# A change to a kernel

A Trainium2 kernel in Tile. Each change is traced through the code before it is run; then its result is given, and at the end why.

## The inputs

From the reference program:

~~~python
D_MODEL = 1024
BATCH = 1
SEQ = 512
DEPTH = 1
GRID_W = 64
CTX_LEN = 256
ATTN_HEADS = 8
ATTN_KV_HEADS = 2
ATTN_HEAD_DIM = 64
ATTN_WINDOW = 128
ATTN_BLOCK = 128
ROPE_BASE = 10000.0
ROPE_PAIRS = ATTN_HEAD_DIM // 4
DN_HEADS = 4
DN_HEAD_DIM = 128
DN_CONV = 5
DN_CHUNK = 64
PEER_HEADS = 8
PEER_KEYS = 128
PEER_EXPERTS = PEER_KEYS * PEER_KEYS
PEER_KEY_DIM = 128
PEER_KEY_HALF = PEER_KEY_DIM // 2
PEER_TOPK = 16
PEER_BLOCK = 128
RMS_EPS = 1e-6
L2_EPS = 1e-6
ATTN_Q = ATTN_HEADS * ATTN_HEAD_DIM
ATTN_KV = ATTN_KV_HEADS * ATTN_HEAD_DIM
DN_WIDTH = DN_HEADS * DN_HEAD_DIM
IN_SPLITS = (ATTN_Q, ATTN_KV, ATTN_KV, 3 * DN_WIDTH, DN_WIDTH, DN_HEADS, DN_HEADS, DN_HEADS, DN_HEADS, 2 * D_MODEL)
IN_COLS = sum(IN_SPLITS)
F32 = jnp.float32
kernel_name = 'hybrid_diffusion_swa_deltanet_peer'
_drawn_inputs = setup_inputs
def setup_inputs(seed: int = 0) -> dict:
    key = jax.random.key(seed)
    ks = jax.random.split(key, 26)
    D = D_MODEL
    L = DEPTH
    nrm = lambda k, shape, scale: jax.random.normal(k, shape, F32) * scale
    def a_log(k):
        return jnp.log(jax.random.uniform(k, (L, DN_HEADS), F32, 1.0, 16.0))
    def dt_bias(k):
        dt = jnp.exp(jax.random.uniform(k, (L, DN_HEADS), F32, math.log(1e-3), math.log(1e-1)))
        return dt + jnp.log(-jnp.expm1(-dt))
    return {
        'x': nrm(ks[0], (BATCH, SEQ, D), 1.0),
        'c': nrm(ks[1], (BATCH, D), 1.0),
        'ctx': nrm(ks[2], (BATCH, CTX_LEN, D), 1.0),
        'c_ctx': nrm(ks[3], (D,), 1.0),
        'w_ada': nrm(ks[4], (L, D, 6 * D), 0.5 * D ** -0.5),
        'b_ada': nrm(ks[5], (L, 6 * D), 0.01),
        'norm_mix': 1.0 + nrm(ks[6], (L, D), 0.01),
        'norm_ffn': 1.0 + nrm(ks[7], (L, D), 0.01),
        'w_in': nrm(ks[8], (L, D, IN_COLS), D ** -0.5),
        'b_gate': nrm(ks[9], (L, 2 * D), 0.01),
        'attn_sink': nrm(ks[10], (L, ATTN_HEADS), 0.5),
        'dn_conv': nrm(ks[11], (L, DN_CONV, 3 * DN_WIDTH), DN_CONV ** -0.5),
        'dn_a_log_f': a_log(ks[12]),
        'dn_dt_bias_f': dt_bias(ks[13]),
        'dn_a_log_b': a_log(ks[14]),
        'dn_dt_bias_b': dt_bias(ks[15]),
        'dn_norm': 1.0 + nrm(ks[16], (L, DN_HEAD_DIM), 0.01),
        'w_br_attn': nrm(ks[17], (L, ATTN_Q, D), ATTN_Q ** -0.5),
        'w_br_dn': nrm(ks[18], (L, DN_WIDTH, D), DN_WIDTH ** -0.5),
        'w_out': nrm(ks[19], (L, D, D), D ** -0.5),
        'peer_wq': nrm(ks[20], (L, D, PEER_HEADS * PEER_KEY_DIM), D ** -0.5),
        'peer_keys': nrm(ks[21], (L, PEER_HEADS, 2, PEER_KEYS, PEER_KEY_HALF), PEER_KEY_HALF ** -0.5),
        'peer_u': nrm(ks[22], (L, PEER_EXPERTS, D), D ** -0.5),
        'peer_v': nrm(ks[23], (L, PEER_EXPERTS, D), PEER_HEADS ** -0.5),
        'final_norm': 1.0 + nrm(ks[24], (D,), 0.01),
    }
def setup_inputs(seed=0):
    import zlib
    import numpy as np
    out = dict(_drawn_inputs(seed))
    spreads = {}
    factors = {'ctx': 3.492,
     'b_ada': 6.116,
     'norm_mix': 8.0,
     'norm_ffn': 64.0,
     'b_gate': 36.795,
     'attn_sink': 8.0,
     'dn_a_log_f': 4.188,
     'dn_dt_bias_f': 2.874,
     'dn_dt_bias_b': 57.973,
     'dn_norm': 39.514,
     'final_norm': 31.562,
     'dn_a_log_b': 8.0}
    for name, (base, spread) in spreads.items():
        noise = np.random.default_rng([zlib.crc32(name.encode()), seed]).standard_normal(out[name].shape)
        drawn = base * np.exp(spread * noise) if base else spread * noise
        out[name] = jnp.asarray(drawn.astype(out[name].dtype))
    for name, factor in factors.items():
        out[name] = (out[name] * factor).astype(out[name].dtype)
    return out
~~~

## The kernel

This version passes the check below. Parts that the changes do not touch are left out, as marked.

~~~python
import math
from contextlib import ExitStack
import numpy as np
import concourse.bass as bass
import concourse.tile as tile
from concourse import mybir
from concourse._compat import with_exitstack
F32 = mybir.dt.float32
F32R = mybir.dt.float32r
BF = mybir.dt.bfloat16
I32 = mybir.dt.int32
U32 = mybir.dt.uint32
AF = mybir.ActivationFunctionType
ALU = mybir.AluOpType
AX = mybir.AxisListType
PSUM = bass.MemoryType.PSUM
P = 128
D = 1024
KC = D // P
SEQ = 512
CTX = 256
NTB = (SEQ + CTX) // P
NLB = SEQ // P
T = SEQ + CTX
EPS = 1e-6
BIG = 1e30
HEADS = 8
KEYS = 128
TOPK = 16
STAIR = [16, 8, 5, 4, 3, 2, 2, 2]
NCAND = sum(STAIR) + 8
GMIN = -200.0
ATT_STEPS = 3
GATE_EVERY = 3
GU, TK, GM, GV = 1.6, 2.2, 1.3, 1.2
QA, KA, QD, KD, VD, ZD, AB, GATE = 0, 512, 768, 1280, 1792, 2304, 2816, 2832
C_ID, C_TF, C_TB, C_IOTA = 0, 1, 2, 3
LEVELS = [16, 32, 64]
C_BD = 4
C_LV = 5
C_ROT = C_LV + len(LEVELS)
NCONST = C_ROT + 1
BASE = 16
def consts_np():
    i = np.arange(P)
    blocks = [np.eye(P)]
    blocks.append((i[:, None] <= i[None, :]) * 1.0)
    blocks.append((i[:, None] >= i[None, :]) * 1.0)
    blocks.append(np.broadcast_to(i[None, :] * 1.0, (P, P)))
    blocks.append((i[:, None] // BASE == i[None, :] // BASE) * 1.0)
    for s in LEVELS:
        same2 = (i[:, None] // (2 * s)) == (i[None, :] // (2 * s))
        diff = (i[:, None] // s) != (i[None, :] // s)
        blocks.append((same2 & diff) * 1.0)
    rot = np.zeros((P, P))
    for b in range(0, P, 32):
        for j in range(16):
            rot[b + 16 + j, b + j] = -1.0
            rot[b + j, b + 16 + j] = 1.0
    blocks.append(rot)
    return np.ascontiguousarray(np.concatenate(blocks, 1), dtype=np.float32)
def rope_np():
    inv = (np.float32(10000.0) ** (-np.arange(16, dtype=np.float32) / np.float32(16))).astype(np.float32)
    t = np.arange(SEQ)
    out = np.zeros((P, 2, SEQ), np.float32)
    for ch in range(P):
        pos = (t // 64, t % 64)[(ch % 64) // 32]
        ang = pos.astype(np.float32) * inv[ch % 16]
        out[ch, 0] = np.cos(ang)
        out[ch, 1] = np.sin(ang)
    return out
def bc(ap, parts, n):
    return bass.AP(tensor=ap.tensor, offset=ap.offset, ap=[[0, parts], [1, n]])
@with_exitstack
def body(ctx: ExitStack, tc: tile.TileContext, I, out, dbg=lambda *a: None):
    nc = tc.nc
    V, S, G, PE, SP = nc.vector, nc.scalar, nc.gpsimd, nc.tensor, nc.sync
    cp = ctx.enter_context(tc.tile_pool(name="cp", bufs=1))
    def const(shape, name, dt=F32):
        return cp.tile(shape, dt, name=name, tag=name)
    dram = ctx.enter_context(tc.tile_pool(name="dram", bufs=1, space=bass.MemoryType.DRAM))
    wp = ctx.enter_context(tc.tile_pool(name="wp", bufs=1))
    mp = ctx.enter_context(tc.tile_pool(name="mp", bufs=1))
    mq_cm = tc.tile_pool(name="mq", bufs=1)
    mq = mq_cm.__enter__()
    def mqt(shape, name, dt=F32, tag=None):
        return mq.tile(shape, dt, name=name, tag=tag or name)
    mh_cm = tc.tile_pool(name="mh", bufs=1)
    mh = mh_cm.__enter__()
    ods = mp.tile([P, 2, 4, SEQ], F32, name="ods", tag="ods")
    od = ods[:, 0].rearrange("p l (h f) -> p l h f", f=P)
    mid = mp.tile([P, 8, SEQ], F32, name="mid", tag="oT")
    def raw_tile():
        return wp.tile([P, D], F32, name="w_raw", tag="w_raw", bufs=4)
    def split(raw, lo_eng=None, view=lambda a: a):
        hi = wp.tile([P, D], F32R, name="w_hi", tag="w_hi", bufs=3)
        lo = wp.tile([P, D], F32R, name="w_lo", tag="w_lo", bufs=3)
        S.copy(hi, raw)
        (lo_eng or G).tensor_tensor(lo, raw, hi.bitcast(F32), op=ALU.subtract)
        return hi, lo
    def mm3(o, lh, ll, rh, rl, start, stop):
        PE.matmul(o, lh, rh, start=start, stop=False)
        PE.matmul(o, lh, rl, start=False, stop=False)
        PE.matmul(o, ll, rh, start=False, stop=stop)
    ph1 = ExitStack()
    m1 = ph1.enter_context(tc.tile_pool(name="m1", bufs=1))
    ma = ph1.enter_context(tc.tile_pool(name="ma", bufs=1))
    cv = ph1.enter_context(tc.tile_pool(name="cv", bufs=1))
    ps = ph1.enter_context(tc.tile_pool(name="ps1", bufs=1, space=PSUM))
    def psum(tag="a", name="pt"):
        return ps.tile([P, 512], F32, name=name, tag=tag, bufs={"a": 4, "s": 3, "o": 1}[tag])
    vrows = cv.tile([96, P], F32, name="vrows")
    cst = const([P, NCONST, P], "cst")
    ci = I["consts"].rearrange("p (n f) -> p n f", f=P)
    r = 0
# ... lines 116 to 121 left out
    nvr = r
    SP.dma_start(cst[:, 0:1], ci[:, 0:1])
    ident = cst[:, C_ID]
    iota = cst[:, C_IOTA]
    xs3 = [mqt([P, 3, D], "x3", tag=t) for t in ("ktm", "vtm")]
    xs = [xs3[i // 3][:, i % 3] for i in range(NTB)]
    wada = []
    def load_wada():
        half, k = divmod(len(wada), KC)
        w = raw_tile()
        SP.dma_start(w, I["w_ada"][0, k * P:(k + 1) * P, half * 1024:(half + 1) * 1024])
        wada.append(w)
    load_wada()
    for tb in range(NTB):
        src = I["ctx"][0, tb * P:(tb + 1) * P] if tb < 2 else I["x"][0, (tb - 2) * P:(tb - 1) * P]
        SP.dma_start(xs[tb], src)
        if tb % 2 and len(wada) < 4:
            load_wada()
    SP.dma_start(cst[:, 1:], ci[:, 1:])
    crows = cv.tile([60, P], F32, name="crows")
    ropet = cv.tile([P, 2, SEQ], F32, name="ropet")
# ... lines 143 to 145 left out
    pt = psum()
# ... lines 147 to 152 left out
    def vc(nm):
        a, b = vofs[nm]
        return vcol[:, a:b]
    scol = const([P, KC, 2], "scol")
    S.activation(scol.rearrange("p k j -> p j k"), vcol[:, 0:16].rearrange("p (j k) -> p j k", j=2), AF.Silu)
    ssum = const([P, NTB], "ssum")
    for tb in range(NTB):
        junk = cv.tile([P, D], F32, name="junk", tag="junk", bufs=1)
        S.activation(junk, xs[tb], AF.Square, accum_out=ssum[:, tb:tb + 1])
    V.tensor_scalar(ssum, ssum, 1.0 / D, EPS, op0=ALU.mult, op1=ALU.add)
    S.activation(ssum, ssum, AF.Sqrt)
    V.reciprocal(ssum, ssum)
    for tb in range(NTB):
        V.tensor_scalar(xs[tb], xs[tb], ssum[:, tb:tb + 1], None, op0=ALU.mult)
    xT = [mqt([P, KC, 256], "xT", tag="qT"), ma.tile([P, KC, 256], F32, name="xT", tag="qTa"),
          ods[:, 1].rearrange("p c f -> p (c f)").rearrange("p (k f) -> p k f", k=KC)]
    n = 0
    for k in range(KC):
        for i in range(3):
# ... lines 172 to 174 left out
            for j in range(2):
                PE.transpose(pt[:, o + j * P:o + (j + 1) * P], xs[2 * i + j][:, k * P:(k + 1) * P], ident)
            (S.copy if n % 2 else V.tensor_copy)(xT[i][:, k], pt[:, o:o + 256])
            n += 1
    acol = const([P, 2, 16], "acol")
    pa_ = psum()
    i = 0
    for half in range(2):
        pts = [psum() for _ in range(2)]
        for k in range(KC):
            if i >= len(wada):
                load_wada()
            w = wada[i]
# ... lines 188 to 190 left out
        arow = cv.tile([2, D], F32, name="arow", tag="junk", bufs=1)
# ... lines 192 to 202 left out
    def load_w(cols, src=None):
# ... lines 204 to 210 left out
        if o < P:
            hi = wp.tile([P, D], F32R, name="w_hi", tag="w_hi", bufs=3)
            lo = wp.tile([P, D], F32R, name="w_lo", tag="w_lo", bufs=3)
# ... lines 214 to 219 left out
    GROUPS = [("ka", 0, [(KA, P)]), ("va", 0, [(KA + P, P)])]
# ... lines 221 to 227 left out
    AHEAD = 2
    wq_ = [load_w(GROUPS[i][2]) for i in range(AHEAD)]
    hL = [mh.tile([P, KC, SEQ], F32R, name=n, tag=n) for n in ("hL_hi", "hL_lo")]
    hC = [m1.tile([P, KC, CTX], F32R, name=n, tag=n) for n in ("hC_hi", "hC_lo")]
# ... lines 232 to 249 left out
    wconv = cv.tile([P, 60], F32, name="wconv")
    pt = psum()
# ... lines 252 to 254 left out
    def proj_cm(o, w, x, n=P):
        hi, lo = w
        for k in range(KC):
            mm3(o, hi[:, k, :n], lo[:, k, :n], x[0][:, k], x[1][:, k], k == 0, k == KC - 1)
# ... lines 259 to 261 left out
    kTa = ma.tile([P, T], F32, name="kTa", tag="kTa")
    va = ma.tile([P, NTB, P], F32, name="va", tag="va")
    qTa = ma.tile([P, 4, SEQ], F32, name="qTa", tag="qTa")
# ... lines 265 to 267 left out
    gates = dram.tile([20, P, SEQ], F32, name="gates")
    def s5(name):
        return cv.tile([P, SEQ], F32, name=name, tag="s5", bufs=3)
    def conv(pin, ofs, n, wcol, o):
        V.tensor_scalar(o, pin[:, ofs:ofs + n], wconv[:, 0, wcol:wcol + 1], None, op0=ALU.mult)
        for t in range(1, 5):
            V.scalar_tensor_tensor(o, pin[:, ofs + t:ofs + t + n], wconv[:, t, wcol:wcol + 1], o, op0=ALU.mult, op1=ALU.add)
    def silu(o, x):
        n = x.shape[-1]
        t = mid[:, 6:8].rearrange("p a f -> p (a f)")[:, :n]
        S.activation(t, x, AF.Tanh)
        V.scalar_tensor_tensor(o, t, 1.0, x, op0=ALU.add, op1=ALU.mult)
    def to_token_major(tmp, n, dst):
        for tbs in (range(0, 4), range(4, 6)):
            pt = psum()
            for i, tb in enumerate(tbs):
                PE.transpose(pt[:, i * n:(i + 1) * n], tmp[:n, tb * P:(tb + 1) * P], ident[:n, :n])
            V.tensor_copy(dst[:, tbs[0]:tbs[0] + len(tbs)], pt[:, :len(tbs) * n].rearrange("p (t f) -> p t f", f=n))
    def group(kind, i, w):
        both = kind in ("k", "v", "ka", "va", "ab")
        n = 16 if kind == "ab" else P
        pl = psum()
# ... lines 290 to 293 left out
        if kind in ("k", "v", "q"):
            wcol = {"k": 4, "v": 8, "q": 0}[kind] + i
            pin = cv.tile([P, T + 8], F32, name="pin", tag="pin", bufs=2)
# ... lines 297 to 300 left out
            if both:
                S.copy(pin[:, 2:2 + CTX], pc[:, :CTX])
                co = cv.tile([P, T], F32, name="co", tag="co", bufs=2)
# ... lines 304 to 309 left out
                if kind == "k":
                    for tb in range(NTB):
                        junk = cv.tile([P, P], F32, name="jk", tag="jk", bufs=2)
# ... lines 313 to 324 left out
        elif kind in ("va", "ab"):
            tmp = cv.tile([P, T], F32, name="co", tag="co", bufs=2)
# ... lines 327 to 346 left out
    g, beta, Gc, nG, eG, etail, gt, nbe = (ct[n] for n in ("g", "beta", "Gc", "nG", "eG", "etail", "gt", "nbe"))
# ... lines 348 to 354 left out
    def norms():
        V.tensor_scalar(rk, kss, EPS, None, op0=ALU.add)
        S.activation(rk, rk, AF.Sqrt)
        V.reciprocal(rk, rk)
        V.tensor_scalar(rq, qss, EPS, None, op0=ALU.add)
        S.activation(rq, rq, AF.Sqrt)
        V.reciprocal(rq, rq)
        V.tensor_scalar(rq, rq, P ** -0.5, None, op0=ALU.mult)
        for h in range(4):
            G.tensor_tensor(ktm[:, h], ktm[:, h], rk[:, h, :, None].to_broadcast([P, NTB, P]), op=ALU.mult)
        for d in range(2):
            V.tensor_tensor(rqe[:, d], rq, eG[:, 2:, d * 4:d * 4 + 4].rearrange("p t h -> p h t"), op=ALU.mult)
    def decays():
        par = cv.tile([P, 16], F32, name="par")
        for i, nm in enumerate(("dn_dt_bias_f", "dn_dt_bias_b", "dn_a_log_f", "dn_a_log_b")):
            SP.dma_start(par[:, 4 * i:4 * i + 4], bc(I[nm][0], P, 4))
        xa, e, z, z2, pol = (cv.tile(U8, F32, name=n) for n in ("xa", "ea", "za", "z2", "pol"))
        ealog = cv.tile([P, 8], F32, name="ealog")
# ... lines 373 to 376 left out
        V.tensor_scalar(z, e, 2.0, None, op0=ALU.add)
        V.reciprocal(z, z)
        V.tensor_tensor(z, z, e, op=ALU.mult)
        V.tensor_tensor(z2, z, z, op=ALU.mult)
# ... lines 381 to 384 left out
        V.tensor_tensor(pol, pol, z, op=ALU.mult)
        V.tensor_scalar(xa, xa, 0.0, None, op0=ALU.max)
        V.scalar_tensor_tensor(xa, pol, 2.0, xa, op0=ALU.mult, op1=ALU.add)
        V.scalar_tensor_tensor(g, xa, -1.0, ealog[:, None, :].to_broadcast(U8), op0=ALU.mult, op1=ALU.mult)
        dbg("g", g)
        V.tensor_scalar(g, g, GMIN, None, op0=ALU.max)
        S.activation(beta, gab[:, :, 8:16], AF.Exp, scale=-1.0)
        V.tensor_scalar(beta, beta, 1.0, None, op0=ALU.add)
        V.reciprocal(beta, beta)
        dbg("beta", beta)
        yield
        pt = psum()
        for d in range(2):
            PE.matmul(pt[:, d * 24:(d + 1) * 24], cst[:, C_TF + d], g[:, :, d * 4:d * 4 + 4], start=True, stop=True)
        PE.matmul(pt[:, 48:96], ones, g, start=True, stop=True)
        V.tensor_copy(Gc.rearrange("p t (d h) -> p d t h", d=2), pt[:, :48].rearrange("p (d t h) -> p d t h", d=2, h=4))
        V.tensor_scalar(nG, Gc, -1.0, None, op0=ALU.mult)
# ... lines 402 to 404 left out
        S.activation(gt, pt[:, 48:96].rearrange("p (t c) -> p t c", c=8), AF.Exp)
        V.scalar_tensor_tensor(nbe, beta, -1.0, eG, op0=ALU.mult, op1=ALU.mult)
        yield
    SC = 64 ** -0.5
    oTd = dram.tile([P, 4, SEQ], F32, name="oTd")
    pms = [ods.rearrange("p a b f -> p (a b f)")[:, i * 1280:(i + 1) * 1280].rearrange("p (c f) -> p c f", c=2) for i in range(3)]
    turn = {"pm": 0, "PT": 0, "ot": 0}
    def rotate(name, slots):
        turn[name] += 1
        return slots[turn[name] % len(slots)]
    def attention(l):
        po = psum("o")
        groups = [att_group(l, gk, po) for gk in range(2)]
        while groups:
            step(groups, 2)
            yield
        ot = rotate("ot", [mid[:, s] for s in (4, 5)])
        S.copy(ot, po)
        S.dma_start(oTd[:, :, l * P:(l + 1) * P], ot.rearrange("p (c t) -> p c t", c=4))
    def att_group(l, gk, po):
        k0, k1 = max(0, l - 1), min(NLB - 1, l + 1)
        blocks = [2 + b for b in range(k0, k1 + 1)] + [0, 1]
        nk = len(blocks)
        n = (nk - 2) * P
        nm, mx, sm = (cv.tile([P, 4, 2], F32, name=n_, tag=n_, bufs=2) for n_ in ("nm", "mx", "sm"))
        pr = slice(gk * 64, (gk + 1) * 64)
        for c0 in (0, 2):
# ... lines 432 to 436 left out
            for c in (c0, c0 + 1):
                lhs = qTa[pr, c, l * P:(l + 1) * P]
                pw = psum("s")
                PE.matmul(pw[:, :n], lhs, kTa[pr, CTX + k0 * P:CTX + k0 * P + n], start=True, stop=False)
                if l > 0:
                    PE.matmul(pw[:, 0:P], identb, mB[0], start=False, stop=(l == NLB - 1))
                if l < NLB - 1:
                    PE.matmul(pw[:, n - P:n], identb, mB[1], start=False, stop=True)
                pws.append(pw)
                PE.matmul(pc[:, (c - c0) * 256:(c - c0 + 1) * 256], lhs, kTa[pr, 0:CTX], start=True, stop=True)
            V.tensor_reduce(mx[:, cs, 1], pc.rearrange("p (c f) -> p c f", c=2), axis=AX.X, op=ALU.max)
            for c in (c0, c0 + 1):
# ... lines 449 to 455 left out
            es = cv.tile([P, 2], F32, name="es", tag="es", bufs=2)
# ... lines 457 to 465 left out
            groups = [(b, min(b + 2, nk)) for b in range(0, nk, 2)]
            for i in range(len(groups) + 1):
                if i < len(groups):
                    b0, b1 = groups[i]
                    pt = psum()
# ... lines 471 to 474 left out
                    PTs[i] = rotate("PT", [mid[:, s] for s in range(4)])
                    (S.copy if i % 2 else V.tensor_copy)(PTs[i][:, :(b1 - b0) * 256], pt[:, :(b1 - b0) * 256])
                if i:
                    b0, b1 = groups[i - 1]
# ... lines 479 to 482 left out
    def chain(*gens):
        for x in gens:
            yield from x
    def step(gens, n=1):
        for x in list(gens[:n]):
            if next(x, "end") == "end":
                gens.remove(x)
    att = [chain(*[attention(l) for l in range(NLB)])]
    pending = []
    for i in range(NP1 + 1):
        wq_.append(load_w(GROUPS[i + AHEAD][2]))
        todo, pending = pending, []
        if i < NP1:
            gen = group(*GROUPS[i][:2], wq_[i])
            next(gen)
            pending.append(gen)
            if GROUPS[i][0] == "v" and GROUPS[i][1] == 0:
                gen = decays()
                next(gen)
                pending.append(gen)
        for gen in todo:
            next(gen, None)
        if i > 6:
            for _ in range(ATT_STEPS):
                step(att)
    while att:
        step(att)
    norms()
    dbg("ktm", ktm); dbg("vtm", vtm); dbg("qT", qT); dbg("gab", gab)
    dbg("kss", kss); dbg("qss", qss)
    ph1.close()
    ph2 = ExitStack()
    ps = ph2.enter_context(tc.tile_pool(name="ps2", bufs=1, space=PSUM))
    dn = ph2.enter_context(tc.tile_pool(name="dn", bufs=1))
    def psum(name="pt"):
        return ps.tile([P, 512], F32, name=name, tag="d", bufs=8)
    od_seen = set()
    BATCH = [[(0, 0), (0, 1), (1, 0), (1, 1)], [(0, t) for t in range(2, 6)], [(1, t) for t in range(2, 6)]]
    NU = 12
    slot = {u: i for i, u in enumerate([(0, t) for t in range(6)] + [(1, t) for t in range(6)])}
    def b4(ap, n=4):
        return ap[:, None, :].to_broadcast([P, n, P])
    def v4(pt):
        return pt.rearrange("p (t f) -> p t f", f=P)
    def dt4(name, bufs):
        return dn.tile([P, 4, P], F32, name=name, tag=name, bufs=bufs)
# ... lines 529 to 531 left out
    t_slots = [blk(ods[:, 1, i]) for i in range(4)]
    dm_slot = t_slots.pop()
    ic = const([P, BASE], "ic")
    V.tensor_reduce(ic, ident.rearrange("p (b c) -> p c b", c=BASE), axis=AX.X, op=ALU.add)
    bd = cst[:, C_BD]
    heads = {}
    def col(a, d, t, h):
        return a[:, t, d * 4 + h:d * 4 + h + 1]
    def dn_front(h):
        kT = dn.tile([P, NTB, P], F32, name="kT", tag="kT", bufs=1)
        KK = dn.tile([P, NTB, P], F32, name="KK", tag="KK", bufs=1)
        KQ = dn.tile([P, NLB, P], F32, name="KQ", tag="KQ", bufs=2)
        for t0, t1 in ((0, 2), (2, 6)):
            pt = psum()
            for t in range(t0, t1):
                PE.transpose(pt[:, (t - t0) * P:(t - t0 + 1) * P], ktm[:, h, t], ident)
            S.copy(kT[:, t0:t1], v4(pt[:, :(t1 - t0) * P]))
        yield
        for t0, t1 in ((0, 2), (2, 6)):
            pt = psum()
            for t in range(t0, t1):
                PE.matmul(pt[:, (t - t0) * P:(t - t0 + 1) * P], kT[:, t], kT[:, t], start=True, stop=True)
            S.copy(KK[:, t0:t1], v4(pt[:, :(t1 - t0) * P]))
        Ac = dn.tile([P, NU, BASE], F32, name="Ac", tag="Ac", bufs=1)
        Tc = dn.tile([P, NU, BASE], F32, name="Tc", tag="Tc", bufs=2)
        As = []
        while h >= 2 and heads[h - 2]["left"]:
            yield
        for bi, us in enumerate(BATCH):
            A, Dm = a_slots[(3 * h + bi) % 6], dm_slot
            As.append(A)
            pD = psum()
            for i, (d, t) in enumerate(us):
                sl = slice(i * P, (i + 1) * P)
                PE.matmul(pD[:, sl], col(g, d, t, h).to_broadcast([P, P]), cst[:, C_TF + d], start=True, stop=False)
                PE.matmul(pD[:, sl], identb, mA[d], start=False, stop=True)
            for i, (d, t) in enumerate(us):
                S.activation(Dm[:, i], pD[:, i * P:(i + 1) * P], AF.Exp, scale=-1.0, bias=col(Gc, d, t, h))
            for i, (d, t) in enumerate(us):
                V.scalar_tensor_tensor(A[:, i], KK[:, t], col(beta, d, t, h), Dm[:, i], op0=ALU.mult, op1=ALU.mult)
            G.tensor_tensor(Dm, A, b4(bd), op=ALU.mult)
            parts = [(0, 2), (2, 4)] if bi == 0 else [(0, 4)]
            for i0, i1 in parts:
                s0 = slot[us[i0]]
                V.tensor_reduce(Ac[:, s0:s0 + i1 - i0], Dm[:, i0:i1].rearrange("p u (b c) -> p u c b", c=BASE), axis=AX.X, op=ALU.add)
            yield
        Ac0, Ac1 = Ac[:, :6], Ac[:, 6:]
        V.tensor_tensor(Ac0, Ac0, Ac1, op=ALU.add)
        V.tensor_tensor(Ac0, ic[:, None, :].to_broadcast([P, 6, BASE]), Ac0, op=ALU.subtract)
        n = 6 * BASE
        ad = dram.tile([P, n], F32, name=f"ad{h}")
        SP.dma_start(ad, Ac0.rearrange("p u c -> p (u c)"))
        rep = dn.tile([P, BASE, 6, BASE], F32, name="rep", tag="rep", bufs=1)
        SP.dma_start(rep.rearrange("p k u c -> p (k u c)"),
                     bass.AP(tensor=ad.tensor, offset=ad.offset, ap=[[BASE * n, P // BASE], [0, BASE], [1, BASE * n]]))
        pt = psum()
        for t in range(NLB):
            PE.matmul(pt[:, t * P:(t + 1) * P], kT[:, t + 2], qT[:, h, t * P:(t + 1) * P], start=True, stop=True)
        S.copy(KQ, v4(pt))
        V.tensor_copy(Tc, ic[:, None, :].to_broadcast([P, NU, BASE]))
        yield
        for m in range(1, BASE):
            for d in range(2):
                us = slice(d * 6, d * 6 + 6)
                j = BASE - 1 - m if d == 0 else m
                ks = slice(j, BASE) if d == 0 else slice(0, j + 1)
                nk = m + 1
                pr = Ac1
                V.tensor_tensor(pr[:, :, :nk], Tc[:, us, ks], rep[:, ks, :, j].rearrange("p k u -> p u k"), op=ALU.mult)
                V.tensor_reduce(Tc[:, us, j], pr[:, :, :nk], axis=AX.X, op=ALU.add)
            if m % 3 == 0:
                yield
        heads[h] = dict(KQ=KQ, A=As, Tc=Tc, unit={}, left=3)
    def dn_batch(h, bi):
        us = BATCH[bi]
        hd = heads[h]
        A, Tc = hd["A"][bi], hd["Tc"]
        Tt = t_slots[(3 * h + bi) % 3]
        Zt = dt4("Zt", 2)
        parts = [(0, 2, 0, 0), (2, 4, 1, 0)] if bi == 0 else [(0, 4, us[0][0], 2)]
        for i0, i1, d, t0 in parts:
            n = i1 - i0
            s0 = slot[us[i0]]
            V.tensor_tensor(Tt[:, i0:i1].rearrange("p u (b c) -> p u b c", c=BASE),
                            Tc[:, s0:s0 + n, None, :].to_broadcast([P, n, P // BASE, BASE]),
                            bd.rearrange("p (b c) -> p b c", c=BASE)[:, None].to_broadcast([P, n, P // BASE, BASE]), op=ALU.mult)
        at = None
        if bi:
            at = dt4("at", 3)
            pD2 = psum()
            for i, (d, t) in enumerate(us):
                sl = slice(i * P, (i + 1) * P)
                PE.matmul(pD2[:, sl], col(g, d, t, h).to_broadcast([P, P]), cst[:, C_TF + d], start=True, stop=False)
                PE.matmul(pD2[:, sl], identb, mB[d], start=False, stop=True)
            for i, (d, t) in enumerate(us):
                S.activation(at[:, i], pD2[:, i * P:(i + 1) * P], AF.Exp, bias=col(nG, d, t, h))
            G.tensor_tensor(at, at, hd["KQ"], op=ALU.mult)
        yield
        pt = psum()
        for i in range(4):
            PE.transpose(pt[:, i * P:(i + 1) * P], Tt[:, i], ident)
        S.copy(Zt, v4(pt))
        NL = len(LEVELS)
        for l in range(NL):
            B, X = dt4("B", 2), dt4("X", 2)
            G.tensor_tensor(B, A, b4(cst[:, C_LV + l]), op=ALU.mult)
            yield
            px = psum()
            for i in range(4):
                PE.matmul(px[:, i * P:(i + 1) * P], B[:, i], Zt[:, i], start=True, stop=True)
            S.copy(X, v4(px))
            yield
            pz = psum()
            for i in range(4):
                PE.matmul(pz[:, i * P:(i + 1) * P], Tt[:, i], X[:, i], start=True, stop=True)
            V.tensor_tensor(Zt, Zt, v4(pz), op=ALU.subtract)
            if l < NL - 1:
                pt = psum()
                for i in range(4):
                    PE.matmul(pt[:, i * P:(i + 1) * P], X[:, i], Tt[:, i], start=True, stop=True)
                V.tensor_tensor(Tt, Tt, v4(pt), op=ALU.subtract)
        Zb, Ze, WT = dt4("Zb", 4), ze_slot, dt4("WT", 4)
        for o, f in ((Ze, nbe), (Zb, beta)):
            for i0, i1, d, t0 in parts:
                n = i1 - i0
                V.tensor_tensor(o[:, i0:i1], Zt[:, i0:i1], f[:, t0:t0 + n, d * 4 + h:d * 4 + h + 1].to_broadcast([P, n, P]), op=ALU.mult)
        pt = psum()
        for i, (d, t) in enumerate(us):
            PE.matmul(pt[:, i * P:(i + 1) * P], ktm[:, h, t], Ze[:, i], start=True, stop=True)
        S.copy(WT, v4(pt))
        for i, u in enumerate(us):
            hd["unit"][u] = (Zb[:, i], WT[:, i], at[:, i] if bi else None)
        hd["left"] -= 1
    scanned = set()
    def dn_scan(h):
        unit = heads[h]["unit"]
        order = [[0, 1, 2, 3, 4, 5], [1, 0, 5, 4, 3, 2]]
        Sx = None
        for step in range(6):
            tt = [order[d][step] for d in range(2)]
            pv = psum()
            for d in range(2):
                Zu, Wu, _ = unit[d, tt[d]]
                sl = slice(d * P, (d + 1) * P)
                PE.matmul(pv[:, sl], Zu, vtm[:, h, tt[d]], start=True, stop=(step == 0))
                if step:
                    PE.matmul(pv[:, sl], Wu, Sx[:, d], start=False, stop=True)
            vn, vt = (dn.tile([P, 2, P], F32, name=n, tag=n, bufs=2) for n in ("vn", "vt"))
            if step < 5:
                for d in range(2):
                    S.activation(vt[:, d], pv[:, d * P:(d + 1) * P], AF.Copy, scale=etail[:, tt[d], d * 4 + h:d * 4 + h + 1])
            if step >= 2:
                V.tensor_copy(vn, pv[:, :256].rearrange("p (d f) -> p d f", d=2))
            if step >= 2:
                po = psum()
                for d in range(2):
                    l = tt[d] - 2
                    PE.matmul(po[:, d * 256:d * 256 + P], qT[:, h, l * P:(l + 1) * P], Sx[:, d], start=True, stop=True)
            yield
            if step < 5:
                pS = psum()
                Sn = dn.tile([P, 2, P], F32, name="Sx", tag="Sx", bufs=2)
                for d in range(2):
                    PE.matmul(pS[:, d * P:(d + 1) * P], ktm[:, h, tt[d]], vt[:, d], start=True, stop=True)
                if step == 0:
                    V.tensor_copy(Sn, pS[:, :256].rearrange("p (d f) -> p d f", d=2))
                else:
                    for d in range(2):
                        V.scalar_tensor_tensor(Sn[:, d], Sx[:, d], gt[:, tt[d], d * 4 + h:d * 4 + h + 1],
                                               pS[:, d * P:(d + 1) * P], op0=ALU.mult, op1=ALU.add)
            if step >= 2:
                for d in range(2):
                    PE.matmul(po[:, d * 256 + P:d * 256 + 256], unit[d, tt[d]][2], vn[:, d], start=True, stop=True)
                for d in range(2):
                    l = tt[d] - 2
                    o = od[:, l, h]
                    if (l, h) not in od_seen:
                        od_seen.add((l, h))
                        V.tensor_scalar(o, po[:, d * 256:d * 256 + P], rqe[:, d, h, l:l + 1], None, op0=ALU.mult)
                    else:
                        V.scalar_tensor_tensor(o, po[:, d * 256:d * 256 + P], rqe[:, d, h, l:l + 1], o, op0=ALU.mult, op1=ALU.add)
                    V.scalar_tensor_tensor(o, po[:, d * 256 + P:d * 256 + 256], rq[:, h, l:l + 1], o, op0=ALU.mult, op1=ALU.add)
            if step < 5:
                Sx = Sn
            if step == 1:
                dbg(f"S{h}", Sn)
            yield
        scanned.add(h)
    arows = dram.tile([4, D], F32, name="arows")
    def gate_group(i):
        kind, c, cols = GROUPS[i]
        pl = psum()
        proj_cm(pl, wq_[i], hL)
        e = dn.tile([P, SEQ], F32, name="ge", tag="ge", bufs=2)
        if kind == "z":
            S.activation(e, pl, AF.Tanh, scale=0.5)
            V.scalar_tensor_tensor(e, e, 1.0, pl, op0=ALU.add, op1=ALU.mult)
            S.dma_start(gates[16 + c], e)
        else:
            S.activation(e, pl, AF.Tanh, scale=0.5, bias=hbg[:, c:c + 1])
            S.dma_start(gates[c], e)
    def ada_half(n, half):
        c0 = 2 * D + n * 512
        for k2 in range(2 * half, 2 * half + 2):
            w = raw_tile().rearrange("p (k f) -> p k f", k=2)
            SP.dma_start(w, I["w_ada"][0, k2 * 256:(k2 + 1) * 256, c0:c0 + 512].rearrange("(k p) f -> p k f", p=P))
            for kk in range(2):
                k = 2 * k2 + kk
                if k == 0:
                    V.tensor_scalar(acc_slot, w[:, kk], scol[:, k, 0:1], None, op0=ALU.mult)
                else:
                    V.scalar_tensor_tensor(acc_slot, w[:, kk], scol[:, k, 0:1], acc_slot, op0=ALU.mult, op1=ALU.add)
    def ada_row(n):
        c0 = 2 * D + n * 512
        br = raw_tile()[:1, :512]
        SP.dma_start(br, I["b_ada"][0:1, c0:c0 + 512])
        pt = psum()
        PE.matmul(pt[:1, :], ones[:, :1], acc_slot, start=True, stop=True)
        V.tensor_tensor(br, pt[:1, :], br, op=ALU.add)
        SP.dma_start(arows[n // 2:n // 2 + 1, (n % 2) * 512:(n % 2 + 1) * 512], br)
    def beside():
        n = 0
        for i in range(NP1, len(GROUPS)):
            if i + AHEAD < len(GROUPS) and len(wq_) <= i + AHEAD:
                wq_.append(load_w(GROUPS[i + AHEAD][2]))
            gate_group(i)
            yield
            if i % 2 and n < 8:
                ada_half(n, 0)
                yield
# ... lines 762 to 766 left out
    front = [chain(*[dn_front(h) for h in range(4)])]
    batches = [(h, bi) for h in range(4) for bi in range(3)]
    live, scans, nscan = [], [], 0
    side = [beside()]
    tick = 0
    oss = dn.tile([P, NLB, 4], F32, name="oss")
    while front or live or batches or scans or nscan < 4:
        ahead = (len(heads) - 1) - (batches[0][0] if batches else 3)
        if ahead < 1:
            step(front)
        while len(live) < 2 and batches and batches[0][0] in heads and (
                batches[0][1] < 2 or batches[0][0] == 0 or batches[0][0] - 1 in scanned):
            live.append(dn_batch(*batches.pop(0)))
        step(live, 2)
        if nscan < 4 and nscan in heads and heads[nscan]["left"] == 0:
            scans.append(dn_scan(nscan))
            nscan += 1
        step(scans)
        tick += 1
        if tick % GATE_EVERY == 0:
            step(side)
    print("ticks", tick, "left", len(side))
    for l in range(NLB):
        for h in range(4):
            junk = dn.tile([P, 2, P], F32, name="vn", tag="vn", bufs=2)[:, 0]
# ... lines 792 to 796 left out
    V.tensor_tensor(od, od, oss[:, :, :, None].to_broadcast([P, NLB, 4, P]), op=ALU.mult)
    while side:
        step(side)
    ph2.close()
    mh_cm.__exit__(None, None, None)
    mq_cm.__exit__(None, None, None)
    pp = ctx.enter_context(tc.tile_pool(name="pp", bufs=1))
    h2g = pp.tile([P, D], F32, name="h2g")
    x2d = dram.tile([NLB, P, D], F32, name="x2d")
    scd = dram.tile([NLB, P, HEADS, 2 * KEYS], F32, name="scd")
    ph3 = ExitStack()
    ps = ph3.enter_context(tc.tile_pool(name="ps3", bufs=1, space=PSUM))
    mg = ph3.enter_context(tc.tile_pool(name="mg", bufs=1))
    def psum(tag="a", name="pt"):
        return ps.tile([P, 512], F32, name=name, tag="a", bufs=8)
    def gst(shape, name, dt=F32, bufs=1, tag=None):
        return mg.tile(shape, dt, name=name, tag=tag or name, bufs=bufs)
# ... lines 814 to 818 left out
    V.tensor_scalar(gt1b, gt1b, 0.5, None, op0=ALU.mult)
    SP.dma_start(nfb, bc(I["norm_ffn"][0], P, D))
    V.scalar_tensor_tensor(a2b, a2b, 1.0, nfb, op0=ALU.add, op1=ALU.mult)
# ... lines 822 to 826 left out
        pt = psum()
# ... lines 828 to 831 left out
    for h in range(4):
        szh.append(gst([P, SEQ], "sz", tag="gA" if h % 2 else "gD", bufs=2))
        SP.dma_start(szh[h], gates[16 + h])
    oT = gst([P, 2, 4, SEQ], "oT", F32R)
    oT_hi, oT_lo = oT[:, 0], oT[:, 1]
    for c in range(4):
        SP.dma_start(mid[:, c], oTd[:, c])
        S.copy(oT_hi[:, c], mid[:, c])
        V.tensor_tensor(oT_lo[:, c], mid[:, c], oT_hi[:, c].bitcast(F32), op=ALU.subtract)
    dT = gst([P, 2, 4, SEQ], "dT", F32R)
    dT_hi, dT_lo = dT[:, 0], dT[:, 1]
    for h in range(4):
        pt = psum()
# ... lines 845 to 847 left out
        V.scalar_tensor_tensor(f, pt, hnorm, szh[h], op0=ALU.mult, op1=ALU.mult)
        S.copy(dT_hi[:, h], f)
        V.tensor_tensor(dT_lo[:, h], f, dT_hi[:, h].bitcast(F32), op=ALU.subtract)
    dbg("dT", dT_hi.bitcast(F32))
    yT_hi = gst([P, KC, SEQ], "yT_hi", F32R)
    yT_lo = gst([P, KC, SEQ], "yT_lo", F32R)
    for m in range(KC):
# ... lines 855 to 870 left out
        V.scalar_tensor_tensor(gA, gA, 1.0, pA, op0=ALU.add, op1=ALU.mult)
        V.scalar_tensor_tensor(gD, gD, 1.0, pB, op0=ALU.add, op1=ALU.mult)
        V.tensor_tensor(gA, gA, gD, op=ALU.add)
        S.copy(yT_hi[:, m], gA)
        V.tensor_tensor(yT_lo[:, m], gA, yT_hi[:, m].bitcast(F32), op=ALU.subtract)
    qp = mg.tile([P, HEADS, SEQ], F32, name="qp", tag="dT")
    h2T_hi = mp.tile([P, KC, SEQ], F32R, name="h2T_hi", tag="oT")
    h2T_lo = mp.tile([P, KC, SEQ], F32R, name="h2T_lo", tag="ods")
    r2 = gst([P, NLB], "r2")
    PAIRS = ((3, 2), (0, 1))
    def out_proj(pair):
# ... lines 882 to 896 left out
        for l in pair:
            x = xs[l]
            h = h2g if l == NLB - 1 else gst([P, D], "h2t", bufs=2)
            for j in range(2):
                js = slice(j * 512, (j + 1) * 512)
# ... lines 902 to 911 left out
            hs[l] = h
        return hs
    def transpose_h2(hs):
        for l, h in hs.items():
            for k0 in (0, 4):
                pt = psum()
                for k in range(4):
                    PE.transpose(pt[:, k * P:(k + 1) * P], h[:, (k0 + k) * P:(k0 + k + 1) * P], ident)
                pv = pt.rearrange("p (k t) -> p k t", k=4)
                hh = h2T_hi[:, k0:k0 + 4, l * P:(l + 1) * P]
                S.copy(hh, pv)
                V.tensor_tensor(h2T_lo[:, k0:k0 + 4, l * P:(l + 1) * P], pv, hh.bitcast(F32), op=ALU.subtract)
    def queries(pair):
        t0 = min(pair) * P
        ts = slice(t0, t0 + 256)
        for h in range(HEADS):
            raw = raw_tile()
            SP.dma_start(raw.rearrange("p (k f) -> p k f", f=P),
                         I["peer_wq"][0, :, h * P:(h + 1) * P].rearrange("(k p) f -> p k f", p=P))
            hi, lo = (a.rearrange("p (k f) -> p k f", f=P) for a in split(raw))
            pt = psum()
            for k in range(KC):
                mm3(pt[:, :256], hi[:, k], lo[:, k], h2T_hi[:, k, ts], h2T_lo[:, k, ts], k == 0, k == KC - 1)
            S.copy(qp[:, h, ts], pt[:, :256])
    def scores(l):
        for h in range(0, HEADS, 2):
            pt = psum()
            for j in range(2):
                PE.matmul(pt[:, j * 256:(j + 1) * 256], qp[:, h + j, l * P:(l + 1) * P], keysT[:, h + j], start=True, stop=True)
            sce = gst([P, 512], "sce", tag="gA", bufs=2)
            S.copy(sce, pt)
            S.dma_start(scd[l, :, h:h + 2].rearrange("p h f -> p (h f)"), sce)
    hs = out_proj(PAIRS[0])
# ... lines 945 to 954 left out
    ND = 3
    DT = ND * P
    LG = ND
    UT_ = I["peer_u"][0]
    VT_ = I["peer_v"][0]
    NBLK = KEYS
    GRP = 4
    TB = 64
    Gd = dram.tile([DT // TB, KEYS, KEYS, TB], F32, name="Gd")
    Ad = [dram.tile([KEYS, GRP, DT], F32, name=f"Ad{i}") for i in range(NBLK // GRP)]
    gp = ctx.enter_context(tc.tile_pool(name="gp", bufs=1))
    gateg = gp.tile([P, P], F32, name="gateg")
    exi = gp.tile([P, P], I32, name="exi")
    act = gp.tile([P, P], F32, name="act")
    accg = gp.tile([P, D], F32, name="accg")
    st1 = ExitStack()
    ctx.enter_context(tc.manual_schedule(engines={mybir.EngineType.Pool}))
    ps = st1.enter_context(tc.tile_pool(name="ps4", bufs=1, space=PSUM))
    pk = st1.enter_context(tc.tile_pool(name="pk", bufs=1))
    def pkt(shape, name, dt=F32, bufs=1):
        return pk.tile(shape, dt, name=name, tag=name, bufs=bufs)
    def topk(l):
# ... lines 977 to 1028 left out
        V.tensor_reduce(gsum, ge, axis=AX.X, op=ALU.add)
# ... lines 1030 to 1035 left out
        pt = ps.tile([P, 512], F32, name="pm", tag="m", bufs=2)
# ... lines 1037 to 1044 left out
        V.tensor_scalar(ei, eT, 7, None, op0=ALU.arith_shift_right)
# ... lines 1046 to 1051 left out
    def gate_matrices(l):
        while l not in ready:
# ... lines 1054 to 1056 left out
        for t0 in range(0, P, TB):
            stg = pkt([P, KEYS, TB], "stg")
            for t in range(t0, t0 + TB + 4, 4):
# ... lines 1060 to 1070 left out
                if prev is not None:
                    tp, o1, o2 = prev
                    pt = ps.tile([P, 512], F32, name="pm", tag="m", bufs=2)
# ... lines 1074 to 1081 left out
    def gather_u():
        for j in range(P):
            u = gp.tile([P, D], F32, name="grow", tag="grow", bufs=4)
            G.indirect_dma_start(out=u, out_offset=None, in_=UT_, in_offset=bass.IndirectOffsetOnAxis(ap=exi[:, j:j + 1], axis=0))
            V.tensor_tensor_reduce(out=u, in0=u, in1=h2g, scale=1.0, scalar=0.0, op0=ALU.mult, op1=ALU.add,
                                   accum_out=act[:, j:j + 1])
            yield 1.2
        S.activation(act, act, AF.Gelu_apprx_tanh)
        V.tensor_tensor(act, act, gateg, op=ALU.mult)
    def gather_v():
        for j in range(P):
            v = gp.tile([P, D], F32, name="grow", tag="grow", bufs=4)
            G.indirect_dma_start(out=v, out_offset=None, in_=VT_, in_offset=bass.IndirectOffsetOnAxis(ap=exi[:, j:j + 1], axis=0))
            if j == 0:
                V.tensor_scalar(accg, v, act[:, 0:1], None, op0=ALU.mult)
            else:
                V.scalar_tensor_tensor(accg, v, act[:, j:j + 1], accg, op0=ALU.mult, op1=ALU.add)
            yield 1.2
    class Side:
        def __init__(self, gen):
            self.gen, self.owed, self.done = gen, 0.0, False
        def run(self, us):
            self.owed += us
            while self.owed > 0 and not self.done:
                c = next(self.gen, None)
                if c == 0.0:
                    self.owed = 0.0
                if c is None:
                    self.done = True
                else:
                    self.owed -= c
    def transpose_u(b):
        u = raw_tile()
        SP.dma_start(u, UT_[b * P:(b + 1) * P])
        hi = wp.tile([P, D], F32R, name="w_hi", tag="w_hi", bufs=3)
        lo = wp.tile([P, D], F32R, name="w_lo", tag="w_lo", bufs=3)
        for j in range(2):
            js = slice(j * 512, (j + 1) * 512)
            pt = ps.tile([P, 512], F32, name="pu", tag="u", bufs=4)
# ... lines 1121 to 1131 left out
    for b in range(NBLK):
# ... lines 1133 to 1135 left out
        pa = ps.tile([P, 512], F32, name="pa", tag="a", bufs=2)
# ... lines 1137 to 1154 left out
    ps = st2.enter_context(tc.tile_pool(name="ps5", bufs=1, space=PSUM))
    pk = st2.enter_context(tc.tile_pool(name="pk2", bufs=1))
    pacc = [[ps.tile([P, 512], F32, name=f"pacc{l}{j}") for j in range(2)] for l in range(ND)]
# ... lines 1158 to 1170 left out
        V.tensor_tensor(wl, w, wh.bitcast(F32), op=ALU.subtract)
# ... lines 1172 to 1192 left out
        V.tensor_tensor(o, o, x, op=ALU.add)
        rs = pkt([P, 1], "rs", bufs=2)
        S.activation(x, o, AF.Square, accum_out=rs)
# ... lines 1196 to 1198 left out
        V.scalar_tensor_tensor(o, o, rs, fnb, op0=ALU.mult, op1=ALU.mult)
        SP.dma_start(out[0, l * P:(l + 1) * P], o)
    st2.close()
_INS = ["x", "c", "ctx", "c_ctx", "w_ada", "b_ada", "norm_mix", "norm_ffn", "w_in", "b_gate", "attn_sink", "dn_conv",
        "dn_a_log_f", "dn_dt_bias_f", "dn_a_log_b", "dn_dt_bias_b", "dn_norm", "w_br_attn", "w_br_dn", "w_out",
        "peer_wq", "peer_keys", "peer_u", "peer_v", "final_norm"]
def build(debug=(), stop=None, **inputs):
    import concourse.bacc as bacc
    nc = bacc.Bacc("TRN2", target_bir_lowering=False, num_devices=1)
    arrays, I = {}, {}
    inputs = dict(inputs, consts=consts_np(), rope=rope_np())
    for name in _INS + ["consts", "rope"]:
        a = np.ascontiguousarray(inputs[name])
        arrays[f"in_{name}_dram"] = a
        I[name] = nc.dram_tensor(f"in_{name}_dram", a.shape, mybir.dt.from_np(a.dtype), kind="ExternalInput").ap()
    out = nc.dram_tensor("out_0_dram", (1, SEQ, D), F32, kind="ExternalOutput").ap()
    def dbg(name, ap):
        if name in debug:
            shp = tuple(ap.shape)
            t = nc.dram_tensor("dbg_" + name, shp, ap.dtype, kind="ExternalOutput").ap()
            nc.sync.dma_start(t, ap)
    with tile.TileContext(nc, schedule_with_timeline_sim=True) as tc:
        body(tc, I, out, dbg)
    return nc, arrays
def kernel(**inputs):
    from concourse.bass_utils import run_bass_kernel_spmd
    nc, arrays = build(**inputs)
    r = run_bass_kernel_spmd(nc, [arrays], core_ids=[0])
    return r.results[0]["out_0_dram"]
~~~

## The check

Each version is built for the chip and then run in the instruction-level simulator with its race detector on. The run must end, and the outputs must be finite and agree with the reference within bounds. A version can fail by a data race, a semaphore race, a deadlock, NaN or inf, wrong values, a read of memory that it has not written, or a refusal by the build. The simulator fills memory that was never written with NaN and refuses most reads of bytes that still belong to an earlier tile. Tile gives a tile its slot at its first write; tiles of one tag take their slots in the order in which the code first writes them, while other ready work may be reordered; a deadlock over slots is found when the kernel is built.

## Change 1, to the kernel above

~~~diff
--- before.py
+++ after.py
@@ -31,7 +31,9 @@
 NCAND = sum(STAIR) + 8
 GMIN = -200.0
 ATT_STEPS = 3
-GATE_EVERY = 3
+GATE_EVERY = 2
+FIRST = 2000
+LIVE = 3
 GU, TK, GM, GV = 1.6, 2.2, 1.3, 1.2
 QA, KA, QD, KD, VD, ZD, AB, GATE = 0, 512, 768, 1280, 1792, 2304, 2816, 2832
 C_ID, C_TF, C_TB, C_IOTA = 0, 1, 2, 3
@@ -514,8 +516,8 @@
     ph2 = ExitStack()
     ps = ph2.enter_context(tc.tile_pool(name="ps2", bufs=1, space=PSUM))
     dn = ph2.enter_context(tc.tile_pool(name="dn", bufs=1))
-    def psum(name="pt"):
-        return ps.tile([P, 512], F32, name=name, tag="d", bufs=8)
+    def psum(tag="d", name="pt"):
+        return ps.tile([P, 512], F32, name=name, tag=tag, bufs={"d": 7, "g": 1}[tag])
     od_seen = set()
     BATCH = [[(0, 0), (0, 1), (1, 0), (1, 1)], [(0, t) for t in range(2, 6)], [(1, t) for t in range(2, 6)]]
     NU = 12
@@ -539,7 +541,6 @@
         return a[:, t, d * 4 + h:d * 4 + h + 1]
     def dn_front(h):
         kT = dn.tile([P, NTB, P], F32, name="kT", tag="kT", bufs=1)
-        KK = dn.tile([P, NTB, P], F32, name="KK", tag="KK", bufs=1)
         KQ = dn.tile([P, NLB, P], F32, name="KQ", tag="KQ", bufs=2)
         for t0, t1 in ((0, 2), (2, 6)):
             pt = psum()
@@ -547,16 +548,17 @@
                 PE.transpose(pt[:, (t - t0) * P:(t - t0 + 1) * P], ktm[:, h, t], ident)
             S.copy(kT[:, t0:t1], v4(pt[:, :(t1 - t0) * P]))
         yield
+        while h >= 2 and heads[h - 2]["left"]:
+            yield
+        KK = {}
         for t0, t1 in ((0, 2), (2, 6)):
             pt = psum()
             for t in range(t0, t1):
-                PE.matmul(pt[:, (t - t0) * P:(t - t0 + 1) * P], kT[:, t], kT[:, t], start=True, stop=True)
-            S.copy(KK[:, t0:t1], v4(pt[:, :(t1 - t0) * P]))
+                KK[t] = pt[:, (t - t0) * P:(t - t0 + 1) * P]
+                PE.matmul(KK[t], kT[:, t], kT[:, t], start=True, stop=True)
         Ac = dn.tile([P, NU, BASE], F32, name="Ac", tag="Ac", bufs=1)
         Tc = dn.tile([P, NU, BASE], F32, name="Tc", tag="Tc", bufs=2)
         As = []
-        while h >= 2 and heads[h - 2]["left"]:
-            yield
         for bi, us in enumerate(BATCH):
             A, Dm = a_slots[(3 * h + bi) % 6], dm_slot
             As.append(A)
@@ -568,7 +570,7 @@
             for i, (d, t) in enumerate(us):
                 S.activation(Dm[:, i], pD[:, i * P:(i + 1) * P], AF.Exp, scale=-1.0, bias=col(Gc, d, t, h))
             for i, (d, t) in enumerate(us):
-                V.scalar_tensor_tensor(A[:, i], KK[:, t], col(beta, d, t, h), Dm[:, i], op0=ALU.mult, op1=ALU.mult)
+                V.scalar_tensor_tensor(A[:, i], KK[t], col(beta, d, t, h), Dm[:, i], op0=ALU.mult, op1=ALU.mult)
             G.tensor_tensor(Dm, A, b4(bd), op=ALU.mult)
             parts = [(0, 2), (2, 4)] if bi == 0 else [(0, 4)]
             for i0, i1 in parts:
@@ -602,12 +604,15 @@
             if m % 3 == 0:
                 yield
         heads[h] = dict(KQ=KQ, A=As, Tc=Tc, unit={}, left=3)
+    batched = set()
     def dn_batch(h, bi):
         us = BATCH[bi]
         hd = heads[h]
         A, Tc = hd["A"][bi], hd["Tc"]
+        while h and ((h - 1, bi) not in batched or (bi == 2 and (h - 1, 6) not in scanned)):
+            yield
         Tt = t_slots[(3 * h + bi) % 3]
-        Zt = dt4("Zt", 2)
+        Zt = dt4("Zt", 3)
         parts = [(0, 2, 0, 0), (2, 4, 1, 0)] if bi == 0 else [(0, 4, us[0][0], 2)]
         for i0, i1, d, t0 in parts:
             n = i1 - i0
@@ -633,13 +638,11 @@
         S.copy(Zt, v4(pt))
         NL = len(LEVELS)
         for l in range(NL):
-            B, X = dt4("B", 2), dt4("X", 2)
-            G.tensor_tensor(B, A, b4(cst[:, C_LV + l]), op=ALU.mult)
-            yield
+            X = dt4("X", 3)
             px = psum()
             for i in range(4):
-                PE.matmul(px[:, i * P:(i + 1) * P], B[:, i], Zt[:, i], start=True, stop=True)
-            S.copy(X, v4(px))
+                PE.matmul(px[:, i * P:(i + 1) * P], A[:, i], Zt[:, i], start=True, stop=True)
+            V.tensor_tensor(X, v4(px), b4(cst[:, C_LV + l]), op=ALU.mult)
             yield
             pz = psum()
             for i in range(4):
@@ -650,6 +653,8 @@
                 for i in range(4):
                     PE.matmul(pt[:, i * P:(i + 1) * P], X[:, i], Tt[:, i], start=True, stop=True)
                 V.tensor_tensor(Tt, Tt, v4(pt), op=ALU.subtract)
+        while len(batched) < 3 * h + bi or (h and bi and (h - 1, 2 if bi == 1 else 6) not in scanned):
+            yield
         Zb, Ze, WT = dt4("Zb", 4), ze_slot, dt4("WT", 4)
         for o, f in ((Ze, nbe), (Zb, beta)):
             for i0, i1, d, t0 in parts:
@@ -662,6 +667,7 @@
         for i, u in enumerate(us):
             hd["unit"][u] = (Zb[:, i], WT[:, i], at[:, i] if bi else None)
         hd["left"] -= 1
+        batched.add((h, bi))
     scanned = set()
     def dn_scan(h):
         unit = heads[h]["unit"]
@@ -669,6 +675,9 @@
         Sx = None
         for step in range(6):
             tt = [order[d][step] for d in range(2)]
+            scanned.add((h, step))
+            while any((d, tt[d]) not in unit for d in range(2)):
+                yield
             pv = psum()
             for d in range(2):
                 Zu, Wu, _ = unit[d, tt[d]]
@@ -690,7 +699,7 @@
             yield
             if step < 5:
                 pS = psum()
-                Sn = dn.tile([P, 2, P], F32, name="Sx", tag="Sx", bufs=2)
+                Sn = dn.tile([P, 2, P], F32, name="Sx", tag="Sx", bufs=3)
                 for d in range(2):
                     PE.matmul(pS[:, d * P:(d + 1) * P], ktm[:, h, tt[d]], vt[:, d], start=True, stop=True)
                 if step == 0:
@@ -716,11 +725,11 @@
             if step == 1:
                 dbg(f"S{h}", Sn)
             yield
-        scanned.add(h)
+        scanned.add((h, 6))
     arows = dram.tile([4, D], F32, name="arows")
     def gate_group(i):
         kind, c, cols = GROUPS[i]
-        pl = psum()
+        pl = psum("g")
         proj_cm(pl, wq_[i], hL)
         e = dn.tile([P, SEQ], F32, name="ge", tag="ge", bufs=2)
         if kind == "z":
@@ -745,7 +754,7 @@
         c0 = 2 * D + n * 512
         br = raw_tile()[:1, :512]
         SP.dma_start(br, I["b_ada"][0:1, c0:c0 + 512])
-        pt = psum()
+        pt = psum("g")
         PE.matmul(pt[:1, :], ones[:, :1], acc_slot, start=True, stop=True)
         V.tensor_tensor(br, pt[:1, :], br, op=ALU.add)
         SP.dma_start(arows[n // 2:n // 2 + 1, (n % 2) * 512:(n % 2 + 1) * 512], br)
@@ -771,17 +780,15 @@
     tick = 0
     oss = dn.tile([P, NLB, 4], F32, name="oss")
     while front or live or batches or scans or nscan < 4:
-        ahead = (len(heads) - 1) - (batches[0][0] if batches else 3)
-        if ahead < 1:
+        with tc.high_priority(offset=FIRST):
             step(front)
-        while len(live) < 2 and batches and batches[0][0] in heads and (
-                batches[0][1] < 2 or batches[0][0] == 0 or batches[0][0] - 1 in scanned):
-            live.append(dn_batch(*batches.pop(0)))
-        step(live, 2)
-        if nscan < 4 and nscan in heads and heads[nscan]["left"] == 0:
-            scans.append(dn_scan(nscan))
-            nscan += 1
-        step(scans)
+            while len(live) < LIVE and batches and batches[0][0] in heads:
+                live.append(dn_batch(*batches.pop(0)))
+            step(live, LIVE)
+            if nscan < 4 and nscan in heads and (0, 0) in heads[nscan]["unit"]:
+                scans.append(dn_scan(nscan))
+                nscan += 1
+            step(scans, 4)
         tick += 1
         if tick % GATE_EVERY == 0:
             step(side)
~~~

### Trace

**1. The diff, hunk by hunk.**
- Constants: `GATE_EVERY` goes from 3 to 2; `FIRST` and `LIVE` are new.
- `psum`: tag "d" has 7 banks and "g" has 1.
- `dn_front`: the SBUF tile KK goes. KK becomes slices of two "d" banks, and the wait on `left` moves ahead of them.
- `V.scalar_tensor_tensor` reads KK from PSUM.
- `dn_batch`: new waits on `batched` and `scanned`; Zt and X get 3 buffers; B goes, and the level mask is applied to the product.
- `dn_scan`: per-step marks, a wait on `unit`, Sx with 3 buffers.
- Gate and ada rows use "g".
- Main loop: the `ahead` gate goes, three batches are live, up to four scans step, all under `high_priority`.
- Left out: the lines defining `a_slots`, `ze_slot` and `acc_slot`, and part of `beside`.

**2. Space.** PSUM: 7 + 1 = 8 banks of 2 KiB, which is all of it. SBUF per partition: KK −3072, B −4096, Zt +2048, X +2048, Sx +1024, a net −2048. No growth.

**3. Is masking after the matmul the same function?** The old X is `(A∘M)^T Zt`; the new one is `M∘(A^T Zt)`. Tt starts as Tc times `bd`, so Zt is exactly block diagonal with blocks of 16. M is symmetric and constant on blocks of s, with s = 16, 32, 64. Block (I,J) of the product is `A[J,I]^T Zt[J,J]`, so M factors out. After level 0, Zt and Tt are block diagonal at 32, then at 64, matching `LEVELS`. A is finite: masked entries come from an `Exp` already consumed unmasked by the old A. Same values.

**4. Operand legality.** `V.tensor_tensor(X, v4(px), b4(...))` has one PSUM input and one SBUF input. The A instruction has KK in PSUM, Dm in SBUF and a pointer scalar. The Trainium skill (PSUM) allows a VectorE instruction one PSUM tensor input and does not count pointer scalars. Matmul operands A and Zt are in SBUF. Legal.

**5. Do matmuls into one KK bank spoil one another?** Each has `start=True, stop=True` on its own columns. `start` clears bits, not data, and nothing accumulates later. The two KK tiles occupy whole banks, and other tiles are in other banks. Closed.

**6. Can the 7 "d" banks block?** KK holds 2 across two yields of the front. A batch holds none across a yield: px, pz and pt are all evacuated before it. A scan holds `po` across its yield, while pv is finished by vt and vn. With two scans past step 2 at once: at most 2 + 2 + transient pv and po = 6. Even three held `po` tiles plus KK and the new pv and po would be 7 at most. In code order a bank is always free. Tag "g": pl is consumed inside `gate_group` before the next "g" tile, and likewise pt in `ada_row`.

**7. Ticks by hand.** Front 0: kT at 1, KK and batches at 2 to 4, KQ and Tc at 5, the m loop yields at 6 to 10, `heads[0]` at 11, where front 1 begins its kT. Batches (0,0), (0,1), (0,2) run segments at 11 to 15: one for at, three for levels, one final. All complete at 15 in that order. Scan 0 enters steps at 15, 17, 19, 21, 23, 25 and adds (0,6) at 27. Front 1 sets `heads[1]` at 21. (1,0) and (1,1) run from 21 to 25; (1,2) waits for (0,6) and runs from 28 to 32. Front 2, with left[0] = 0 since 15, takes KK at 22 and sets `heads[2]` at 31.

Scan 1 starts at 25, enters step 2 at 29, waits until 32, and adds (1,6) at 40. (2,0) and (2,1) run from 31 to 35; (2,2) waits and runs from 41 to 45. Front 3 passes its wait at 33 and sets `heads[3]` at 42. Scan 2 starts at 35 and holds at step 2 until 45. Scan 3 starts at 46. (3,2) waits on (2,6), which is added by scan 2 alone. Python terminates: no wait depends on a later batch.

**8. `at`, 3 buffers.** Does the fourth tile find a slot? at(0,1), at(0,2) and at(1,1) are live at 21. at(1,2) is first written at 28, after scan 0 ended at 27. The suspicion is at(2,1) overtaking at(1,2) while scan 0 still holds two: it starts at 31, after both events, so (1,1), (1,2), (2,1) make 3. at(2,2) comes at 41, after (1,6) at 40. at(3,1) comes at 42 with (2,1) and (2,2): 3. The front's length after `left` reaches 0 (ten ticks) exceeds the scan's remaining eight, so the margin is narrow but fixed by Python.

**9. Zb and WT, 4 buffers.** `len(batched) < 3 * h + bi` enforces order. (1,0) is fourth. (1,1) waits for (0,2) in `scanned`, entered only after steps 0 and 1 read (0,0): live are (0,1), (0,2), (1,0), (1,1). (1,2) waits for (0,6). (2,0) joins at most the three of head 1: at most 4. The pattern repeats for heads 2 and 3. Closed.

**10. Sx, vn, vt.** Sx: one scan in transition holds 2 and another holds 1, matching 3 buffers. At 35 to 40, scans 1 and 2 overlap with that count, and scan 0 is gone. vn and vt: one each per scan across the yield, two scans, 2 buffers. Scan 3 starts at 46 after scan 1 ended at 40, so no third scan is active. Closed.

**11. Hand-managed slots.** Tt is `t_slots[bi]`, since (3h+bi) % 3 = bi; the wait for (h-1, bi) in `batched` comes before the first write. `a_slots` repeat after two heads, and front h writes after left of h-2 is 0, when all A reads have been issued in code. Tile orders those writes behind the reads. Dm and Ze are used within one segment without a yield. Tc and KQ (2 buffers) are first written after the same wait. Ac, rep and kT stay in sequential fronts. Any overlap among the unseen slot views cannot be decided here.

**12. Zt, X and priority.** Live batches never exceed 3, so 3 buffers of each suffice. `high_priority` moves instruction priority only; data dependences and first-write order within a tag remain. Because every tag is feasible in code order, the earliest unfinished instruction can always proceed.

**13. Remaining uses.** The old `scanned.add(h)` reader is removed with the loop; all remaining printed readers use pairs. `unit` entries are read only after the new membership wait. `od_seen` is keyed by (l,h), so interleaved scans do not mix.

**14. Weighing.** No fault was found. The riskiest new access is the first write of at(2,1) or at(3,1) with three buffers and overlapped heads; it is closed by `(bi == 2 and (h - 1, 6) not in scanned)` with the tick count of step 8. Next is KK held in PSUM, closed by the bank count of step 6. Residual risk lies in the omitted slot definitions. The forecast is that the version will pass.

Verdict before the run: it passes the check (chance of passing: 85 in 100).

### Result

The version passed the check.

## Why change 1 passed

A near version deadlocked:

~~~text
DeadlockException: Deadlock detected!
Tile Sx_4429 (needed by I-4432, InstTensorScalarPtr from kernel.py::709) is waiting for a slot of tag 'Sx' (without tag= or offset=, a tile's tag is its name) of pool 'dn' (bufs=2); all of that tag's slots are held by Sx_4359, Sx_4404.
Tile w_hi_5802 (needed by I-5804, InstTensorCopy from kernel.py::100) is waiting for a slot of tag 'w_hi' (without tag= or offset=, a tile's tag is its name) of pool 'wp' (bufs=3); all of that tag's slots are held by w_hi_5673, w_hi_5716, w_hi_5759.
[cut]
~~~

From that version to this one:

~~~diff
--- before.py
+++ after.py
@@ -700,5 +700,5 @@
             if step < 5:
                 pS = psum()
-                Sn = dn.tile([P, 2, P], F32, name="Sx", tag="Sx", bufs=2)
+                Sn = dn.tile([P, 2, P], F32, name="Sx", tag="Sx", bufs=3)
                 for d in range(2):
                     PE.matmul(pS[:, d * P:(d + 1) * P], ktm[:, h, tt[d]], vt[:, d], start=True, stop=True)
~~~

The easiest break is the state tile of `dn_scan`. With scans of several heads stepped in one loop, each scan keeps `Sx` until its next `Sn` is written, because `V.scalar_tensor_tensor(Sn[:, d], Sx[:, d], ...` reads the old tile while writing the new one. A step therefore needs two slots, and a second scan in progress keeps one more.

Counting ticks: scan 2 writes its first `Sn` at tick 36. Scan 1 writes its step-4 `Sn` at 37, still holding its step-3 tile. Scans 2 and 3 meet the same way at 48, 49 and 50. Each peak is three, and no third scan holds one, so `bufs=3` is exactly enough.

With `bufs=2`, the message shows `Sx_4429`, needed by an `InstTensorScalarPtr`, waiting while `Sx_4359` and `Sx_4404` hold both slots. That instruction type fits the update after step 0. The holders are likely scan 1's step-3 tile and scan 2's first: one is released only by the blocked update, the other only by a later update that needs a slot of the same tag. The `w_hi` wait is likely a consequence.

The deciding rule comes from the code's lifetimes and the message: a tag needs slots for all tiles live together. In the earlier kernel, `heads[nscan]["left"] == 0` and the wait on `batches[0][0] - 1 in scanned` kept scans from overlapping.

The trace in hindsight. The forecast was right. Step 10 decided it: "one scan in transition holds 2 and another holds 1, matching 3 buffers" is the count that the near version lacks. The tick schedule of step 7 supports it: scan 1 ends at 40, scan 2 starts at 35, scan 3 at 46.



Step 14 ranked `at` and KK in PSUM as riskiest and did not name `Sx`, though step 10 had closed it. Step 11 left the omitted slot views open, and step 12 assumed how `high_priority` behaves. The pass settles both for this build in the simulator only; a chip was not run.

To carry over. When a change lets several generators that carry state interleave, count for each tag the old and new tile of the one advancing plus every tile held by the others, and compare that peak with `bufs`.
